# A change to a kernel

A Trainium2 kernel in raw Bass. Each change is traced through the code before it is run; then its result is given, and at the end why.

## The inputs

From the reference program:

~~~python
D_MODEL = 1024
BATCH = 1
SEQ = 256
DEPTH = 2
HEAD_DIM = 64
BLOCK = 128
A_Q_HEADS = 8
A_KV_HEADS = 2
A_WINDOW = 128
B_Q_HEADS = 8
B_KV_HEADS = 2
CMP_LEN = 32
CMP_STRIDE = 16
CMP_HIDDEN = 128
SLC_LEN = 64
N_SLC = 16
N_LOCAL_SLC = 2
B_WINDOW = 512
D_FF = 2816
CONV_WIDTH = 3
ROPE_THETA = 10000.0
EPS = 1e-6
TINY = 1e-30
A_WIDTH = A_Q_HEADS * HEAD_DIM
A_KV_WIDTH = A_KV_HEADS * HEAD_DIM
B_WIDTH = B_Q_HEADS * HEAD_DIM
B_KV_WIDTH = B_KV_HEADS * HEAD_DIM
N_NSA_GATES = 3 * B_Q_HEADS
IN_SIZES = (A_WIDTH, A_KV_WIDTH, A_KV_WIDTH,
            B_WIDTH, B_KV_WIDTH, B_KV_WIDTH, B_KV_WIDTH, B_KV_WIDTH, B_KV_WIDTH, B_KV_WIDTH,
            N_NSA_GATES, D_MODEL, D_MODEL)
IN_COLS = sum(IN_SIZES)
MIX_WIDTH = D_MODEL
ATTN_HEADS = 8
ATTN_HEAD_DIM = 64
ATTN_DIM = ATTN_HEADS * ATTN_HEAD_DIM
CONV_DIM = D_MODEL // 4
POOL_WINDOWS = (2, 4, 8, 16)
N_POOL_GROUPS = len(POOL_WINDOWS)
POOL_DIM = D_MODEL // 4
POOL_GD = POOL_DIM // N_POOL_GROUPS
Q_BLOCK = 128
def setup_inputs(seed=0):
    out = dict(first_inputs(seed))
    for name, value in second_inputs(seed + 1).items():
        if name != "x":
            out[name + "_2"] = value
    return out
def setup_inputs(seed=0):
    import zlib
    import numpy as np
    out = dict(_drawn_inputs(seed))
    spreads = {}
    factors = {'cmp_b1': 4.194, 'ffn_conv_b': 3.927, 'pool_scale_2': 4.378}
    for name, (base, spread) in spreads.items():
        noise = np.random.default_rng([zlib.crc32(name.encode()), seed]).standard_normal(out[name].shape)
        drawn = base * np.exp(spread * noise) if base else spread * noise
        out[name] = __import__('jax').numpy.asarray(drawn.astype(out[name].dtype))
    for name, factor in factors.items():
        out[name] = (out[name] * factor).astype(out[name].dtype)
    return out
~~~

## The kernel

This version passes the check below. Parts that the changes do not touch are left out, as marked.

~~~python
from contextlib import ExitStack
import numpy as np
import concourse.bass as bass
from concourse import mybir
F32 = mybir.dt.float32
F32R = mybir.dt.float32r
I32 = mybir.dt.int32
ALU = mybir.AluOpType
ACT = mybir.ActivationFunctionType
AX_X = mybir.AxisListType.X
ds = bass.ds
P = 128
S = 256
D = 1024
KD = D // P
DEPTH = 2
FF = 2816
KF = FF // P
HD = 64
# ... lines 20 to 22 left out
SCALE = HD ** -0.5
# ... lines 24 to 26 left out
RING, RAW = 4, 3
# ... lines 28 to 120 left out
PLAN = Plan()
PANELS = [0, 1, 2, 3, 4, 5, 9, 8, 7, 6]
# ... lines 123 to 131 left out
def build(nc, a, out):
# ... lines 133 to 143 left out
    hsA = sb("hsA", [P, KD, 2 * S], F32R)[0]
# ... lines 145 to 203 left out
    U2 = ws("U2", [P, 20, S])
    V2 = ws("V2", [P, 2, 512])
# ... lines 206 to 217 left out
    bank = [ctx.enter_context(nc.psum_tensor(f"bank{n}", [P, 512], F32)) for n in range(8)]
# ... lines 219 to 221 left out
    ident = C("ident")
    B1, PSC, CV2 = 0, 4, 8
    def sem(name):
        return ctx.enter_context(nc.semaphore(name))
# ... lines 226 to 232 left out
    sum_ready, low_ready, tile_out, pass_done = sem("sum_ready"), sem("low_ready"), sem("tile_out"), sem("pass_done")
# ... lines 234 to 241 left out
    vt_ready, vt_out = sem("vt_ready"), sem("vt_out")
# ... lines 243 to 252 left out
    stick_in = sem("stick_in")
# ... lines 254 to 260 left out
    def slot_free(eng, c):
        if c >= RING:
            kind, n = PLAN.free[c - RING]
            eng.wait_ge(sum_ready if kind == "sum" else pass_done, n)
# ... lines 265 to 303 left out
        return bank[EXTRA[t] if t in EXTRA else PLACED.get(t, t % 4)]
# ... lines 305 to 327 left out
    def _(sp):
# ... lines 329 to 354 left out
        def gate(L, j, c):
# ... lines 356 to 366 left out
        for L, p in enumerate(PLAN.one):
# ... lines 368 to 385 left out
            for kind, x, c, _ in p["branch"]:
                if kind == "gate":
                    gate(L, x, c)
                else:
                    d = raw[:, c % RAW, :].rearrange("p (b k n) -> p b k n", b=2, n=256)
                    load(c, [(d[:, b], a[nm][L, :, x * 256:x * 256 + 256].rearrange("(k p) n -> p k n", p=P))
                             for b, nm in enumerate(("w_branch_a", "w_branch_b"))])
            token_major(p["out"], a["w_out"][L])
            for j, (c, _) in enumerate(p["up"]):
# ... lines 395 to 398 left out
        for L, p in enumerate(PLAN.two):
            n = 2 * DEPTH + 3 * L
            def ffn(f, n_):
                for j, (c, _) in enumerate(p["up"][f]):
                    two(c, [a[nm][L, f, :, j * P:j * P + P] for nm in ("ffn_w_gate_2", "ffn_w_up_2")])
                    if j == 6:
                        gains(n_)
                token_major(p["down"][f], a["ffn_w_down_2"][L, f])
            ffn(0, n + 1)
            for s, (c, _) in enumerate(p["in"]):
                panel(c, a["w_in_2"][L], PANELS[s] * 256)
# ... lines 410 to 418 left out
    def _(act):
        seq = Seq(act, act_seq)
        cut, squares = [0], [0]
        def f(out_, in_, func, **kw):
            if func == ACT.Copy:
                return nc.scalar.activation(out_, in_, func, **kw)
            kw.setdefault("bias", 0.0)
            kw.setdefault("scale", 1.0)
            return nc.scalar.activation(out_, in_, func, **kw)
        def split_to(c, part=1):
            while cut[0] < min(2 * c + part + 1, 2 * PLAN.chunks):
                c_, part_ = cut[0] // 2, cut[0] % 2
                cut[0] += 1
                if part_ == 0:
                    act.wait_ge(landed[c_ % RAW], 32 * (c_ // RAW) + 32)
                    slot_free(act, c_)
                x, y = parts(c_)[part_]
                f(whi[c_ % RING][:, x:y], raw[:, c_ % RAW, x:y], ACT.Copy).then_inc(whi_ready, 1)
        def low_copy(t, n=S, scale=1.0):
            act.wait_ge(sum_ready, t + 1)
            if t in EXTRA:
                act.wait_ge(tile_out, t - 3)
            f(low[:, t % 4, 0:n], tile_bank(t)[:, n:2 * n], ACT.Copy, scale=scale).then_inc(low_ready, 1)
# ... lines 442 to 452 left out
        def rsqrt(n, th, which, factor):
# ... lines 454 to 456 left out
            seq.link(f(ns[:, th, k + 3:k + 4], ns[:, th, k + 1:k + 2], ACT.Ln, scale=factor / D, bias=ns[:, th, k + 2:k + 3]))
            f(ns[:, th, k + 3:k + 4], ns[:, th, k + 3:k + 4], ACT.Exp, scale=-0.5).then_inc(r_ready, 1)
        def norm(n, next_c):
            for th in range(2):
# ... lines 461 to 463 left out
                if th:
                    split_to(next_c + 1)
# ... lines 466 to 473 left out
                split_to(next_c)
                high(n, th)
                if th == 0:
                    split_to(next_c + 1, 0)
        def high(n, th):
            for dh in range(2):
                act.wait_ge(ht_ready, h_at(n, th, dh))
                hT = y_bank(th, dh)[:, :].rearrange("p (k t) -> p k t", t=P)
                f(hsA[:, 4 * dh:4 * dh + 4, th * P:th * P + P], hT, ACT.Copy).then_inc(hi_ready, 1)
        def token_major(n, tiles):
            stage = STAGES[n - 1]
            steps = len(stage["groups"])
            for i in range(steps - stage["skew"] + 1):
                split_to(stage["c"] + i + 3)
                if i == min(steps // 2, steps - stage["skew"]):
                    act.preload_act_table_set("natural_log_exp_and_others")
                    act.wait_ge(tile_out, tiles)
# ... lines 491 to 495 left out
        for th in range(2):
# ... lines 497 to 500 left out
            if th == 0:
                high(0, 0)
                split_to(0)
        split_to(1)
        high(0, 1)
        split_to(2)
        for t in range(2):
            low_copy(t)
        act.wait_ge(angles_ready, 1)
        f(sinT[:, :], ang[:, 3, :], ACT.Sin)
        f(cosT[:, :], ang[:, 3, :], ACT.Sin, scale=0.5).then_inc(tables_ready, 1)
        for L, p in enumerate(PLAN.one):
            n0, t0 = 2 * L, p["in"][0][1]
            in_cs = [c for c, _ in p["in"]] + [p[k][n][0] for n in range(2) for k in ("early", "cmp")]
            for c in range(12):
                early = L == 0 and c < 4
                if not early:
                    split_to(in_cs[c] + 3)
                if c in (7, 8):
                    n = c - 7
                    act.wait_ge(cmp_in, 2 * L + n + 1)
                    f(RH[:, n, :, 0:30], PB[:, n, 0:480].rearrange("p (k c) -> p k c", c=30), ACT.Copy).then_inc(cmp_hi, 1)
                if c in (9, 11):
                    low_copy(p["cmp"][c // 2 - 4][1], n=30)
                else:
                    t = p["early"][c // 2 - 4][1] if c > 7 else t0 + 2 * c
                    if t:
                        low_copy(t)
                        low_copy(t + 1)
                if early:
                    split_to(in_cs[c] + 3)
                if c == 3 and L == 0:
                    act.wait_ge(wg_in, 16 * DEPTH)
                    f(wgs[:, :, :, 0:24], wg[:, :, :, :], ACT.Copy).then_inc(wg_hi, 1)
                if c == 4:
                    act.wait_ge(gates_part, L + 1)
                    f(GS[:, :], bank[4][0:48, :], ACT.Copy).then_inc(gates_copied, 1)
                if c == 6:
                    act.wait_ge(gates_sum, L + 1)
                    f(gates[:, :, :], bank[4][:, 0:48].rearrange("p (b n) -> p b n", n=24), ACT.Sigmoid).then_inc(gates_ready, 1)
                if c == 4:
                    act.wait_ge(params_ready, 1)
                    for h in range(2):
                        ins = f(w2cur[:, h, :], w2all[:, L, 0, :], ACT.Copy)
                    ins.then_inc(cur_ready, 1)
                for n, (t, place) in enumerate(KEYS):
                    if t // 2 + 1 == c:
                        act.wait_ge(rope_done, 11 * L + ROPE.index(t) + 1)
                        f(KSW[HD:P, n, :], U1[0:HD, place, :], ACT.Copy)
                        f(KSW[0:HD, n, :], U1[HD:P, place, :], ACT.Copy).then_inc(kswap_done, 1)
                for n, t in enumerate(VALS):
                    if t // 2 + 1 == c:
                        act.wait_ge(vt_ready, 3 * L + n + 1)
                        f(V1[:, n, :, :], bank[5][:, 0:S].rearrange("p (b k) -> p b k", k=P), ACT.Copy).then_inc(vt_out, 1)
                if c in (9, 11):
                    n = c // 2 - 4
                    act.wait_ge(tile_out, p["cmp"][n][1] + 1)
# ... lines 558 to 560 left out
            low_copy(third)
            act.wait_ge(cmp_kv, L + 1)
            act.wait_ge(rope_done, 11 * L + len(ROPE))
            f(KC[:, :], bank[6][:, 0:30], ACT.Copy)
            f(VC[0:N_CMP, :, :], bank[6][0:N_CMP, P:2 * P].rearrange("p (g d) -> p g d", g=2), ACT.Copy).then_inc(cmp_kv_out, 1)
            split_to(p["early"][3][0] + 2)
            low_copy(third + 1)
            act.wait_ge(cmp_x, L + 1)
            f(PC[:, :, :, 0:N_CMP], PC[:, :, :, 0:N_CMP], ACT.Exp, scale=SCALE).then_inc(cmp_e, 1)
            done = len(MAPS) * L
            for i in range(len(MAPS) + SKEW + 3):
                if i in (1, 2):
                    low_copy(fourth + i - 1)
                if i in (2, 3):
                    for n in (2 * i - 4, 2 * i - 3):
                        act.wait_ge(cmp_t, 4 * L + n + 1)
                        f(PCT[0:N_CMP, n, :], bank[6 + n % 2][0:N_CMP, :], ACT.Copy).then_inc(cmp_t_out, 1)
                m = i - SKEW - 2
                if m == len(MAPS) - 1:
                    low_copy(p["fill"])
                if m in LAST_MAP:
# ... lines 582 to 584 left out
                    f(dst(0), src, ACT.Copy).then_inc(o_hi, 1)
                m = i - SKEW
                if m == len(MAPS) + 1:
                    low_copy(p["fill"] + 1)
                    split_to(p["early"][3][0] + 3)
                if 0 <= m < len(MAPS):
# ... lines 591 to 593 left out
                    f(PT[:, m % 2, :], bank[6 + m % 2][:, :], ACT.Copy).then_inc(pt_out, 1)
                if i < len(MAPS):
# ... lines 596 to 602 left out
                    for x in range(nh):
                        p_ = PB[:, i % RINGP, x * keys:(x + 1) * keys]
                        ins = f(p_, p_, ACT.Exp, bias=s_[:, 0, x:x + 1], scale=-1.0, accum_out=s_[:, 1, x:x + 1])
                    ins.then_inc(exp_ready, 1)
                if m == len(MAPS) - 1:
                    split_to(p["early"][3][0] + 3, 0)
# ... lines 609 to 611 left out
                    f(g_[:, n, :], g_[:, n, :], ACT.Sigmoid).then_inc(sg_ready, 1)
            for j in range(EARLY):
                if 0 < j < 3:
                    low_copy(p["fill"] + 1 + j)
                if j == 0:
                    act.wait_ge(tile_out, fourth + 2)
                sigmoids(j)
            def mixed_hi(x):
                for m in range(2):
                    j = 2 * x + m
# ... lines 622 to 632 stand in the diff
                    sigmoids(x)
                if n_ and p["branch"][n_ - 1][0] == "mix":
                    mixed_hi(p["branch"][n_ - 1][1])
            mixed_hi(3)
            nxt = token_major(n0 + 1, p["up"][0][1])
            norm(n0 + 1, nxt)
            act.preload_act_table_set("gelu_apprx_tanh_and_others")
            for j, (c, t) in enumerate(p["up"]):
                s = j % 2
                for n in range(2):
                    low_copy(t + n)
                    split_to(c + 3, n)
# ... lines 645 to 648 left out
                for n in range(2):
                    act.wait_ge(tile_out, t + n + 1)
# ... lines 651 to 653 left out
                    f(CB[:, s, n, :], UB[:, s, n, 2:S + 2], ACT.Identity,
                      scale=convT[:, 2, k:k + 1], bias=convT[:, 3, k:k + 1]).then_inc(c0_ready, 1)
            act.wait_ge(conv_ready, 44 * L + 2 * KF)
            f(CB[:, 1, 0, :], CB[:, 1, 0, :], ACT.Gelu_apprx_tanh).then_inc(act_ready, 1)
            nxt = token_major(n0 + 2, p["up"][-1][1] + 2)
            norm(n0 + 2, nxt)
        for L, p in enumerate(PLAN.two):
            n0 = 2 * DEPTH + 3 * L
            def ffn(k, n_):
                hid0 = KF * (DEPTH + 2 * L + k)
                act.preload_act_table_set("silu_and_others")
                for j, (c, t) in enumerate(p["up"][k]):
                    for n in range(2):
                        low_copy(t + n)
                    split_to(c + 3, 0)
                    act.wait_ge(tile_out, t + 1)
                    if j >= 2:
                        act.wait_ge(hid_ready, hid0 + j - 1)
                    f(CB[:, j % 2, 0, :], UB[:, j % 2, 0, 2:S + 2], ACT.Silu).then_inc(act_ready, 1)
                    split_to(c + 3, 1)
                nxt = token_major(n_, p["up"][k][-1][1] + 2)
                norm(n_, nxt)
            ffn(0, n0 + 1)
            if L == 0:
                f(identR[:, :], ident, ACT.Copy)
# ... lines 679 to 693 stand in the diff
                seq.link(f(s_, s_, ACT.Exp))
                f(s_, s_, ACT.Ln, bias=col[:, 1:2]).then_inc(ln_ready, 1)
            def sticks(h):
                act.wait_ge(cum_ready, 8 * L + h + 1)
                f(AB[:, h % 4, :], z_bank(h)[:, 0:384], ACT.Exp).then_inc(ab_ready, 1)
# ... lines 699 to 708 stand in the diff
            for h in (6, 7):
                sticks(h)
            for s in (2, 3):
                heads_hi(s)
            nxt = token_major(n0 + 2, p["up"][1][0][1])
            norm(n0 + 2, nxt)
            ffn(1, n0 + 3)
    @block.vector
    def _(dve):
        seq = Seq(dve, dve_seq)
        v = nc.vector
        cut = [0]
        def split_to(c, part=1):
            while cut[0] < min(2 * c + part + 1, 2 * PLAN.chunks):
                c_, part_ = cut[0] // 2, cut[0] % 2
                cut[0] += 1
                dve.wait_ge(whi_ready, cut[0])
                x, y = parts(c_)[part_]
                v.tensor_tensor(wlo[c_ % RING][:, x:y], raw[:, c_ % RAW, x:y], whi[c_ % RING][:, x:y].bitcast(F32), ALU.subtract)\
                    .then_inc(wlo_ready, 1)
        def tile_sum(t, dst, n=S, scale=1.0):
            b = t % 4
            dve.wait_ge(low_ready, t + 1)
            if scale == 1.0:
                v.tensor_tensor(dst, tile_bank(t)[:, 0:n], low[:, b, 0:n], ALU.add).then_inc(tile_out, 1)
            else:
                v.scalar_tensor_tensor(dst, tile_bank(t)[:, 0:n], scale, low[:, b, 0:n], ALU.mult, ALU.add).then_inc(tile_out, 1)
# ... lines 736 to 748 left out
        def norm(n, next_c):
            for th in range(2):
# ... lines 751 to 764 left out
                if th == 0:
                    split_to(next_c)
                lower(n, th)
            if n < LAST:
                split_to(next_c + 1)
        def scaled(n, th):
# ... lines 771 to 775 left out
            for dh in range(2):
                v.scalar_tensor_tensor(H[:, th, half(dh)], X[:, th, half(dh)], ns[:, th, 7:8],
                                       G2[:, half(dh)] if n else bank[6 + dh][:, :], ALU.mult, ALU.mult).then_inc(h_ready, 1)
        def lower(n, th):
            for dh in range(2):
                dve.wait_ge(hi_ready, h_at(n, th, dh))
                hi = hsA[:, 4 * dh:4 * dh + 4, th * P:th * P + P]
                v.tensor_tensor(hsA[:, 4 * dh:4 * dh + 4, S + th * P:S + th * P + P],
                                y_bank(th, dh)[:, :].rearrange("p (k t) -> p k t", t=P), hi.bitcast(F32), ALU.subtract)\
                    .then_inc(hs_ready, 1)
        def token_major(n):
            stage = STAGES[n - 1]
            steps = len(stage["groups"])
            for i in range(steps - stage["skew"] + 1):
                split_to(stage["c"] + i + 3)
# ... lines 791 to 814 left out
        split_to(0, 0)
        bias(0, 1, 1, 1.0)
        scaled(0, 1)
        split_to(0)
        turns()
        lower(0, 1)
        split_to(1)
        reduced(3)
        for t in range(2):
            tile_sum(t, U1[:, PLACE[t], :])
        split_to(2)
# ... lines 826 to 828 left out
        def parameters():
            dve.wait_ge(rows_t, 1)
            v.tensor_copy(vecT[:, :], bank[5][:, 0:20])
            for k in range(3):
                v.tensor_copy(convT[:, k, :], bank[5][:, (1 + k) * P:(1 + k) * P + 88])
            v.tensor_copy(convT[:, 3, :], bank[4][:, S:S + 88])
            seq.link(v.tensor_copy(posT[:, :], bank[4][:, S + P:S + 2 * P]))
# ... lines 836 to 838 left out
        for L, p in enumerate(PLAN.one):
            n0, t0 = 2 * L, p["in"][0][1]
            in_cs = [c for c, _ in p["in"]] + [p[k][n][0] for n in range(2) for k in ("early", "cmp")]
            def rope(r):
# ... lines 843 to 845 left out
                v.tensor_tensor(tm[:, r % 2, :], bank[6 + r % 2][:, 0:S], sinT[:, :], ALU.mult).then_inc(swap_used, 1)
# ... lines 847 to 849 left out
            def cmp_build(n):
                dve.wait_ge(tile_out, t0 + 10 + n + 1)
# ... lines 852 to 866 left out
            for c in range(12):
                early = L == 0 and c < 4
                if not early:
                    split_to(in_cs[c] + 3)
                if c in (7, 8):
                    cmp_lo(c - 7)
                if c < 8:
                    for t in (2 * c, 2 * c + 1):
                        if t0 + t >= 2:
                            tile_sum(t0 + t, U1[:, PLACE[t], :])
                elif c in (8, 10):
                    j = c // 2 - 4
                    for n in range(2):
                        tile_sum(p["early"][j][1] + n, gate_place(j)[:, n, :])
                else:
                    tile_sum(p["cmp"][c // 2 - 4][1], HC[:, c // 2 - 4, :], n=30)
# ... lines 883 to 888 left out
                for r, t in enumerate(ROPE):
                    if t // 2 + 1 == c:
                        rope(r)
                if early:
                    split_to(in_cs[c] + 3)
# ... lines 894 to 896 left out
            tile_sum(third, gate_place(2)[:, 0, :])
            split_to(p["early"][3][0] + 2)
            tile_sum(third + 1, gate_place(2)[:, 1, :])
            dve.wait_ge(gates_ready, L + 1)
            dve.wait_ge(cmp_z, L + 1)
            z = [bank[7 - 2 * par][:, 0:P].rearrange("p (b h c) -> p b h c", b=2, h=4) for par in range(2)]
# ... lines 903 to 914 left out
            gate = gates[:, :, :].rearrange("p b (h n) -> p (b h) n", n=3)
            def cmp_normalize():
# ... lines 917 to 920 left out
                seq.link(v.tensor_tensor(stc[:, 3, :], stc[:, 2, :], gate[:, :, 0], ALU.mult))
                v.tensor_tensor(rowsP, rowsP, per_row(3), ALU.mult).then_inc(cmp_p, 1)
            done = len(MAPS) * L
            for i in range(len(MAPS) + SKEW + 3):
                if i == 1:
                    cmp_normalize()
                if i in (2, 3):
                    tile_sum(fourth + i - 2, gate_place(3)[:, i - 2, :])
                if i < len(MAPS):
# ... lines 930 to 938 left out
                    for x in range(nh):
                        ins = v.tensor_tensor_reduce(PB[:, i % RINGP, x * keys:(x + 1) * keys], score_place(i, x, keys), m_, -SCALE,
# ... lines 941 to 959 left out
                if m == len(MAPS) - 1:
                    tile_sum(p["fill"], TA[:, 0, :])
                if m in LAST_MAP:
                    o = LAST_MAP.index(m)
                    dve.wait_ge(o_hi, 12 * L + o + 1)
                    dst, src = o_places(o)
                    v.tensor_tensor(dst(1), src, dst(0).bitcast(F32), ALU.subtract).then_inc(o_done, 1)
            def mixed_lo(x):
                for m in range(2):
                    j = 2 * x + m
# ... lines 970 to 976 stand in the diff
                        dve.wait_ge(mix_ready, 8 * L + x - 1)
                    for n in range(2):
                        tile_sum(t + n, gate_place(x)[:, n, :])
                    if n_ == 1:
                        split_to(c + 3)
                else:
                    if x:
                        dve.wait_ge(mix_ready, 8 * L + 2 * x)
# ... lines 985 to 992 stand in the diff
                    mixed_lo(p["branch"][n_ - 1][1])
            mixed_lo(3)
            nxt = token_major(n0 + 1)
            norm(n0 + 1, nxt)
            dve.wait_ge(ht_ready, h_at(n0 + 1, 1, 1))
            seq.link(v.memset(UB[:, :, :, 0:2], 0.0))
            def conv(j):
                y = CB[:, j % 2]
                for k in (1, 0):
                    for n in range(2):
# ... lines 1003 to 1014 left out
            for j, (c, t) in enumerate(p["up"]):
                if j:
                    conv(j - 1)
                for n in range(2):
                    if j >= 2:
                        dve.wait_ge(conv_ready, 44 * L + 2 * j - 2)
                    tile_sum(t + n, UB[:, j % 2, n, 2:S + 2])
                    split_to(c + 3, n)
            conv(KF - 1)
            nxt = token_major(n0 + 2)
            norm(n0 + 2, nxt)
        for L, p in enumerate(PLAN.two):
            n0 = 2 * DEPTH + 3 * L
            def ffn(k, n_):
                hid0 = KF * (DEPTH + 2 * L + k)
                for j, (c, t) in enumerate(p["up"][k]):
                    if j >= 2:
                        dve.wait_ge(hid_ready, hid0 + j - 1)
                    for n in range(2):
                        tile_sum(t + n, UB[:, j % 2, n, 2:S + 2])
                    split_to(c + 3)
# ... lines 1036 to 1045 stand in the diff
                    dve.wait_ge(cum_ready, 8 * L + h - 3)
                v.tensor_scalar(SP[:, h % 4, :], z_bank(h)[:, 0:384], Z_MAX, None, ALU.min).then_inc(min_ready, 1)
            def softplus(h):
                dve.wait_ge(ln_ready, 8 * L + h + 1)
                v.tensor_tensor(SP[:, h % 4, :], z_bank(h)[:, 0:384], SP[:, h % 4, :], ALU.max).then_inc(sp_ready, 1)
            def heads_lo(s):
                dve.wait_ge(stick_hi, 4 * L + s + 1)
                v.tensor_tensor(hsA[:, s, S:2 * S], bank[6 + s % 2][:, 0:S], hsA[:, s, 0:S].bitcast(F32), ALU.subtract)\
                    .then_inc(stick_done, 1)
            def pooled(n):
                dve.wait_ge(pool_sum, 2 * L + n + 1)
                k = PSC + 2 * L + n
# ... lines 1058 to 1070 stand in the diff
                if h == 5:
                    pooled(1)
                    heads_lo(0)
            for s in range(1, 4):
                heads_lo(s)
            nxt = token_major(n0 + 2)
            norm(n0 + 2, nxt)
            ffn(1, n0 + 3)
    @block.gpsimd
    def _(pool):
        seq = Seq(pool, pool_seq)
        g_ = nc.gpsimd
        def product(hid0, j, other, t=None):
# ... lines 1084 to 1086 left out
            if t is not None:
                pool.wait_ge(tile_out, t + 2)
# ... lines 1089 to 1100 left out
        for l in range(DEPTH):
# ... lines 1102 to 1105 left out
        for l in range(DEPTH):
            pin(wg[:, l, :, :], a["w_in"][l, :, GATE_COL:GA_COL].rearrange("(k p) n -> p k n", p=P), wg_in)
        pin(w2all[:, :, :, :], a["cmp_w2"].rearrange("l t p d -> p l t d"), params_in)
        for l in range(DEPTH):
# ... lines 1110 to 1116 left out
        for L, p in enumerate(PLAN.one):
            t0 = p["in"][0][1]
            for r, t in enumerate(ROPE):
                pool.wait_ge(tile_out, t0 + t + 1)
# ... lines 1121 to 1123 left out
            gate = gates[:, :, :].rearrange("p b (h n) -> p (b h) n", n=3)
            pool.wait_ge(gates_ready, L + 1)
            for m, (u, br) in enumerate(MAPS):
# ... lines 1127 to 1130 left out
                for x in range(nh):
                    p_ = PB[:, m % RINGP, x * keys:(x + 1) * keys]
                    at = 8 * qb + hs[0] + x
                    ins = g_.tensor_scalar(p_, p_, st[:, m % RINGP, 3, x:x + 1], gate[:, at:at + 1, br] if br else 1.0,
                                           ALU.mult, ALU.mult)
                ins.then_inc(probs_ready, 1)
            for j in range(KD):
# ... lines 1138 to 1140 left out
                pool.wait_ge(tile_out, p["mix_tile"][q] + mix_order(q).index((m, 1)) + 1)
# ... lines 1142 to 1149 left out
        for L, p in enumerate(PLAN.two):
            def ffn(k):
                for j, (_, t) in enumerate(p["up"][k]):
                    product(KF * (DEPTH + 2 * L + k), j, UB[:, j % 2, 1, 2:S + 2], t)
                pool.wait_ge(hid_ready, KF * (DEPTH + 2 * L + k + 1))
            ffn(0)
            pool.wait_ge(params_ready, 1)
            pool.wait_ge(tile_out, p["in"][6][1] + 2)
            seq.link(g_.memset(CU[:, :, 0:2], 0.0))
            seq.link(g_.memset(PS[:, :, 0:16], 0.0))
            for n in range(2):
                p_ = U2[:, 18 + n, :]
# ... lines 1162 to 1174 left out
            pool.wait_ge(tile_out, p["in"][8][1] + 2)
            for n in range(2):
                y, t = U2[:, 14 + n, :], U2[:, 16 + n, :]
# ... lines 1178 to 1186 left out
            pool.wait_ge(tile_out, p["in"][9][1] + 2)
            for n in range(2):
                x, y, dst = U2[:, 12 + n, :], U2[:, 14 + n, :], hsA[:, 4 + n, :]
                g_.tensor_tensor(U2[:, 16 + n, :], x, y, ALU.mult)
                seq.link(g_.tensor_tensor(dst[:, 0:S], x, y, ALU.mult))
                g_.tensor_tensor(dst[:, S:2 * S], U2[:, 16 + n, :], dst[:, 0:S].bitcast(F32), ALU.subtract).then_inc(sc_ready, 1)
# ... lines 1193 to 1195 left out
    def _(pe):
        mm = nc.tensor.matmul
        g32 = dict(skip_group_check=True)
        def chunk_here(c):
            pe.wait_ge(wlo_ready, 2 * c + 2)
        def tile(t, c, ks, beside=None, n=S):
            out_, slot = tile_bank(t), c % RING
            assert t not in EXTRA
            if t >= 4:
                pe.wait_ge(tile_out, t - 3)
            for x, (at, rhs) in enumerate(ks):
                def high():
                    return mm(out_[:, 0:2 * n], whi[slot][:, at:at + P], rhs[:, 0:2 * n], start=x == 0, stop=False, **g32)
                def lower():
                    return mm(out_[:, n:2 * n], wlo[slot][:, at:at + P], rhs[:, 0:n], start=False, stop=False, **g32)
                if x % 2:
                    lower()
                    ins = high()
                else:
                    high()
                    ins = lower()
                if x == len(ks) - 1:
                    ins.then_inc(sum_ready, 1)
                if beside is not None:
                    beside(x)
        def in_panel(m, k):
            return k * 256 + m * P
        def in_pair(m, k):
            return (m * KD + k) * P
        def two_tiles(ct, at):
            c, t = ct
            chunk_here(c)
            for m in range(2):
                tile(t + m, c, [(at(m, k), hsA[:, k, :]) for k in range(KD)])
        def transposes(n, th):
            for dh in range(2):
                pe.wait_ge(h_ready, h_at(n, th, dh))
                for x in range(4):
                    k = 4 * dh + x
                    ins = nc.tensor.transpose(y_bank(th, dh)[:, x * P:x * P + P], H[:, th, k * P:k * P + P], ident)
                ins.then_inc(ht_ready, 1)
        def enter(n, chunks, at):
            def both(k, th):
                return hsA[:, k, :].rearrange("p (x t) -> p x t", x=2)[:, :, th * P:th * P + P]
            for c, t in chunks:
                pe.wait_ge(whi_ready, 2 * c + 2)
                for dh in range(2):
                    pe.wait_ge(hs_ready, h_at(n, 0, dh))
                    for m in range(2):
                        if dh == 0 and t + m >= 4 and t + m not in EXTRA:
                            pe.wait_ge(tile_out, t + m - 3)
                        out_ = tile_bank(t + m)[:, :].rearrange("p (x t) -> p x t", x=2)[:, :, 0:P]
                        for k in range(4 * dh, 4 * dh + 4):
                            mm(out_, whi[c % RING][:, at(m, k):at(m, k) + P], both(k, 0), start=k == 0, stop=False, **g32)
                if n == 0 and t == 0:
                    transposes(0, 1)
            if n:
                transposes(n, 1)
            for j, (c, t) in enumerate(chunks):
                chunk_here(c)
                def upper(m, k):
                    out_ = tile_bank(t + m)[:, :].rearrange("p (x t) -> p x t", x=2)[:, :, P:2 * P]
                    return mm(out_, whi[c % RING][:, at(m, k):at(m, k) + P], both(k, 1), start=False, stop=j == 0 and k == KD - 1, **g32)
                def lower(m, k):
                    return mm(tile_bank(t + m)[:, S:2 * S], wlo[c % RING][:, at(m, k):at(m, k) + P], hsA[:, k, 0:S],
                              start=False, stop=j > 0 and k == KD - 1, **g32)
                for dh in range(2):
                    if j == 0:
                        pe.wait_ge(hi_ready, h_at(n, 1, dh))
                        for m in range(2):
                            for k in range(4 * dh, 4 * dh + 4):
                                lower(m, k)
                    pe.wait_ge(hs_ready, h_at(n, 1, dh))
                    for m in range(2):
                        for k in range(4 * dh, 4 * dh + 4):
                            ins = upper(m, k)
                            if j:
                                ins = lower(m, k)
                        if dh:
                            ins.then_inc(sum_ready, 1)
        def token_major(n, src, waits=None, insert=None, lead=None):
# ... lines 1277 to 1279 left out
            def products(i, th, ks=None):
# ... lines 1281 to 1283 left out
                for x, k in enumerate(mine):
# ... lines 1285 to 1293 left out
            for i in range(steps - skew):
                chunk_here(c0 + i)
# ... lines 1296 to 1301 left out
            for i in range(steps - skew, steps):
                chunk_here(c0 + i)
# ... lines 1304 to 1316 left out
        for dh in range(2):
            ins = mm(bank[6 + dh][:, :], ones[:, :], gain0[:, half(dh)], start=True, stop=True, **g32)
# ... lines 1319 to 1321 left out
        for L, p in enumerate(PLAN.one):
            n0, t0 = 2 * L, p["in"][0][1]
            def compress(n):
                c, t = p["cmp"][n]
                out_, slot = tile_bank(t), c % RING
                def product(m):
                    def of(x):
                        k = 8 * m + x
                        if k == 0:
                            chunk_here(c)
                            pe.wait_ge(tile_out, t - 3)
# ... lines 1333 to 1339 left out
            def early_tile(j, m, beside=None):
                c, t = p["early"][j]
                chunk_here(c)
                tile(t + m, c, [(in_pair(m, k), hsA[:, k, :]) for k in range(KD)], beside)
            first = 3 if THREE[n0] else 2
            for c in range(9):
                if c == 0:
                    enter(n0, p["in"][:first], in_panel)
                elif c == 8:
                    for m in range(2):
                        early_tile(0, m, compress(0)(m))
                elif c >= first:
                    two_tiles(p["in"][c], in_panel)
                if c == 4:
                    pe.wait_ge(wg_split, 1)
                    pe.wait_ge(params_ready, 1)
                    for k in range(KD):
                        ins = mm(bank[4][0:48, :], wgs[:, L, k, :], hsA[:, k, :], start=k == 0, stop=k == KD - 1, **g32)
                    ins.then_inc(gates_part, 1)
                if c == 5:
                    pe.wait_ge(gates_copied, L + 1)
                    for b in range(2):
                        g_ = bank[4][:, 24 * b:24 * b + 24]
# ... lines 1363 to 1367 left out
                if c == 2 and L == 0:
                    pe.wait_ge(rows_in, 16 * N_ROWS)
                    for r in range(6):
                        ins = nc.tensor.transpose(bank[5][:, r * P:r * P + P] if r < 4 else bank[4][:, (r - 2) * P:(r - 1) * P],
                                                  rows[:, r, :], ident)
                    ins.then_inc(rows_t, 1)
                for t in (2 * c - 2, 2 * c - 1):
                    if t in ROPE:
                        r = ROPE.index(t)
                        pe.wait_ge(tile_out, t0 + t + 1)
                        if r >= 2:
                            pe.wait_ge(swap_used, 11 * L + r - 1)
                        mm(bank[6 + r % 2][:, 0:S], C("swap"), U1[:, PLACE[t], :], start=True, stop=True, **g32)\
                            .then_inc(swap_ready, 1)
                    if t in VALS:
                        n = VALS.index(t)
                        pe.wait_ge(tile_out, t0 + t + 1)
                        if n:
                            pe.wait_ge(vt_out, 3 * L + n)
                        elif L == 0:
                            pe.wait_ge(params_ready, 1)
                        else:
                            pe.wait_ge(tile_out, t0 + 6)
                        for b in range(2):
                            ins = nc.tensor.transpose(bank[5][:, b * P:b * P + P], U1[:, PLACE[t], b * P:b * P + P], ident)
                        ins.then_inc(vt_ready, 1)
# ... lines 1394 to 1397 left out
            pe.wait_ge(vt_out, 3 * L + 3)
            pe.wait_ge(cur_ready, L + 1)
            pe.wait_ge(swap_used, 11 * L + len(ROPE))
            mm(bank[6][:, 0:30], w2cur[:, :, :].rearrange("p r d -> p (r d)"), HC[:, 0, :], start=True, stop=True, **g32)
            for g in range(2):
                ins = mm(bank[6][0:N_CMP, P + HD * g:P + HD * g + HD], HC[:, 1, N_CMP * g:N_CMP * g + N_CMP], w2all[:, L, 1, :],
# ... lines 1404 to 1408 left out
            for qb in range(2):
                for h in range(8):
                    r, at = HD * (h % 2), (4 * qb + h // 2) * 16
                    ins = mm(bank[7 - 2 * (h % 2)][:, at:at + N_CMP], U1[r:r + HD, QB + h // 2, qb * P:qb * P + P],
# ... lines 1413 to 1416 left out
            pe.wait_ge(tile_out, third + 2)
            done = len(MAPS) * L
            def mixed_tile(c, t, m, b):
                chunk_here(c)
                tile(t, c, [((4 * b + k) * 256 + m * P, hsB[:, 4 * b + k, :]) for k in range(4)])
            for i in range(len(MAPS) + SKEW + 1):
                if i < len(MAPS):
# ... lines 1424 to 1430 left out
                    for x, h in enumerate(hs):
# ... lines 1432 to 1438 left out
                if i in (2, 3):
                    pe.wait_ge(cmp_p, L + 1)
                    for n in (2 * i - 4, 2 * i - 3):
# ... lines 1442 to 1444 left out
                        for x in range(4):
                            ins = nc.tensor.transpose(bank[6 + n % 2][0:N_CMP, x * P:(x + 1) * P], PC[:, qb, 4 * g + x, 0:N_CMP], ident)
                        ins.then_inc(cmp_t, 1)
                m = i - SKEW
                if 0 <= m < len(MAPS):
# ... lines 1450 to 1456 left out
                    for kb in range(nk):
                        for x in range(nh):
                            ins = nc.tensor.transpose(bank[6 + m % 2][:, (kb * nh + x) * P:(kb * nh + x + 1) * P],
                                                      PB[:, m % RINGP, (x * nk + kb) * P:(x * nk + kb + 1) * P], ident)
                    ins.then_inc(pt_ready, 1)
                m = i - SKEW - 1
                if 0 <= m < len(MAPS):
# ... lines 1464 to 1469 left out
                    if m < 2:
                        pe.wait_ge(tile_out, fourth + 2)
# ... lines 1472 to 1475 left out
                    if br == 1:
                        x0 = (hs[0] - 4 * g) * P
                        for e in range(2):
                            mm(bank[2 + o % 2][HD * e:HD * e + HD, 0:n // 2], VC[0:N_CMP, g, :],
                               every_other(PCT[0:N_CMP, 2 * g + qb, x0:x0 + n], e), start=True, stop=False, **g32)
                    for kb in range(qb + 1):
                        for e in range(2):
                            ins = mm(bank[2 + o % 2][HD * e:HD * e + HD, 0:n // 2], V1[:, br, kb, HD * g:HD * g + HD],
# ... lines 1484 to 1493 left out
            for kind, x, c, t in p["branch"]:
                if kind == "gate":
                    two_tiles((c, t), in_pair)
                else:
                    for n, (m, b) in enumerate(mix_order(x)):
                        if x or b:
                            mixed_tile(c, t + n, m, b)
            token_major(n0 + 1, MS, lambda k: (mix_split, 8 * L + k + 1), 2)
            enter(n0 + 1, p["up"][:3], in_pair)
            for ct in p["up"][3:]:
                two_tiles(ct, in_pair)
            token_major(n0 + 2, hid, lambda k: (hid_ready, KF * L + k + 1), 2)
        for L, p in enumerate(PLAN.two):
            n0 = 2 * DEPTH + 3 * L
            def ffn(k, n_):
                enter(n_ - 1, p["up"][k][:3], in_pair)
                for ct in p["up"][k][3:]:
# ... lines 1511 to 1532 stand in the diff
                if s == 1:
                    pe.wait_ge(tile_out, p["in"][8][1] + 2)
                if s == 2:
                    pe.wait_ge(tile_out, p["in"][9][1] + 2)
                if s == 3:
                    pe.wait_ge(ab_ready, done + 3)
                for b_, q_, k_ in pair:
                    mm(b_[:, 0:S], k_[:, 0:P], q_, start=True, stop=False, **g32)
                for b_, q_, k_ in pair:
                    mm(b_[:, S:S + P], k_[:, P:S], q_[:, P:S], start=False, stop=False, **g32)
                for b_, _, _ in pair:
                    mm(b_[:, :].rearrange("p (x t) -> p x t", x=2)[:, :, 0:P], identR[:, :], stickR[:, :, :],
                       start=False, stop=False, **g32).then_inc(z_ready, 1)
            def sums(h):
                b_, s_ = z_bank(h), SP[:, h % 4, :]
                pe.wait_ge(sp_ready, done + h + 1)
                mm(b_[:, 0:S + P], C("ntri"), s_, start=False, stop=False, **g32)
                mm(b_[:, P:S], nones[:, :], s_[:, S:S + P], start=False, stop=True, **g32).then_inc(cum_ready, 1)
            def values(s):
                b_ = bank[6 + s % 2]
                pe.wait_ge(ab_ready, done + 2 * s + 2)
                if s == 1:
                    pe.wait_ge(side_done, 2 * L + 2)
                if s >= 2:
                    pe.wait_ge(stick_done, 4 * L + s - 1)
                for e in range(2):
                    h = 2 * s + e
                    mm(b_[HD * e:HD * e + HD, 0:S], V2[:, 0, h * HD:h * HD + HD], AB[:, h % 4, 0:S], start=True, stop=False, **g32)
                for e in range(2):
                    h = 2 * s + e
# ... lines 1563 to 1577 stand in the diff
            sums(5)
            values(1)
            sums(6)
            def last_heads(out_products):
                out_products([4, 5])
                sums(7)
                values(2)
                out_products([6, 7])
                values(3)
                pe.wait_ge(stick_done, 4 * L + 3)
            def ready(k):
                return (stick_done, 4 * L + k + 1) if k < 4 else (sc_ready, 2 * L + k - 3) if k < 6 else (side_done, 2 * L + k - 5)
            token_major(n0 + 2, hsA, ready, 2, last_heads)
            ffn(1, n0 + 3)
# ... lines 1592 to 1598 left out
def kernel(**inputs):
# ... lines 1600 to 1604 left out
    handles = {n: nc.dram_tensor(f"in_{n}", v.shape, mybir.dt.from_np(v.dtype), kind="ExternalInput").ap()
               for n, v in arrays.items()}
    out = nc.dram_tensor("result", (1, S, D), F32, kind="ExternalOutput").ap()
# ... lines 1608 to 1610 left out
~~~

## The check

Each version is built for the chip and then run in the instruction-level simulator with its race detector on. The run must end, and the outputs must be finite and agree with the reference within bounds. A version can fail by a data race, a semaphore race, a deadlock, NaN or inf, wrong values, a read of memory that it has not written, or a refusal by the build. The simulator fills memory that was never written with NaN and refuses most reads of bytes that still belong to an earlier tile.

## Change 1, to the kernel above

~~~diff
--- before.py
+++ after.py
@@ -622,11 +622,13 @@
                     act.wait_ge(mix_ready, 8 * L + j + 1)
                     f(MS[:, j, 0:S], MX[:, m, :], ACT.Copy).then_inc(mix_hi, 1)
             for n_, (kind, x, c, t) in enumerate(p["branch"]):
-                if n_ != 1:
+                if kind == "gate" and n_ != 1:
                     split_to(c + 3)
                 for n in range(2 if kind == "gate" else 4 if n_ else 0):
                     low_copy(t + n)
-                if n_ == 1:
+                    if kind == "mix" and n == 1:
+                        split_to(c + 3)
+                if n_ < 2:
                     split_to(c + 3)
                 if kind == "gate":
                     act.wait_ge(tile_out, t + 2)
@@ -679,15 +681,6 @@
                 for x in range(2):
                     ins = f(stickR[:, x, :], C("stick"), ACT.Copy)
                 ins.then_inc(stick_in, 1)
-            for n, (c, t) in enumerate(p["in"]):
-                split_to(c + 3)
-                for k in range(2):
-                    low_copy(t + k, scale=SCALE if n < 2 else 1.0)
-                for q in range(4):
-                    if (8 + q) // 2 + 1 == n:
-                        act.wait_ge(vt_ready, 3 * DEPTH + 4 * L + q + 1)
-                        f(V2[:, :, q * P:(q + 1) * P], bank[6 + q % 2][:, 0:S].rearrange("p (b k) -> p b k", k=P), ACT.Copy)\
-                            .then_inc(vt_out, 1)
             def logs(h):
                 s_ = SP[:, h % 4, :]
                 act.wait_ge(min_ready, 8 * L + h + 1)
@@ -699,10 +692,24 @@
             def heads_hi(s):
                 act.wait_ge(stick_pv, 4 * L + s + 1)
                 f(hsA[:, s, 0:S], bank[6 + s % 2][:, 0:S], ACT.Copy).then_inc(stick_hi, 1)
-            for h in range(0, 8):
+            for n, (c, t) in enumerate(p["in"]):
+                if n < 9:
+                    split_to(c + 3)
+                for k in range(2):
+                    if n == 9:
+                        logs(2 * k)
+                    low_copy(t + k, scale=SCALE if n < 2 else 1.0)
+                    if n == 9 and k == 0:
+                        logs(1)
+                        sticks(0)
+                for q in range(4):
+                    if (8 + q) // 2 + 1 == n:
+                        act.wait_ge(vt_ready, 3 * DEPTH + 4 * L + q + 1)
+                        f(V2[:, :, q * P:(q + 1) * P], bank[6 + q % 2][:, 0:S].rearrange("p (b k) -> p b k", k=P), ACT.Copy)\
+                            .then_inc(vt_out, 1)
+            for h in range(3, 8):
                 logs(h)
-                if h >= 2:
-                    sticks(h - 2)
+                sticks(h - 2)
                 if h == 5:
                     heads_hi(0)
             heads_hi(1)
@@ -970,7 +977,7 @@
                     dve.wait_ge(mix_hi, 8 * L + j + 1)
                     v.tensor_tensor(MS[:, j, S:2 * S], MX[:, m, :], MS[:, j, 0:S].bitcast(F32), ALU.subtract).then_inc(mix_split, 1)
             for n_, (kind, x, c, t) in enumerate(p["branch"]):
-                if n_ > 1:
+                if kind == "gate" and n_ > 1:
                     split_to(c + 3)
                 if kind == "gate":
                     if x >= EARLY + 2:
@@ -985,8 +992,8 @@
                     for n, (m, b) in enumerate(mix_order(x)):
                         if x or n:
                             tile_sum(t + n, TA[:, 2 * m + b, :])
-                        if x == 0 and n == 1:
-                            split_to(c + 2)
+                        if n == 1:
+                            split_to(c + 3 if x else c + 2)
                     if x == 0:
                         split_to(c + 3)
                 if n_ and p["branch"][n_ - 1][0] == "mix":
@@ -1036,10 +1043,6 @@
                 nxt = token_major(n_)
                 norm(n_, nxt)
             ffn(0, n0 + 1)
-            for n, (c, t) in enumerate(p["in"]):
-                split_to(c + 3)
-                for k in range(2):
-                    tile_sum(t + k, U2[:, 2 * PANELS[n] + k, :], scale=SCALE if n < 2 else 1.0)
             def clamped(h):
                 dve.wait_ge(z_ready, 8 * L + h + 1)
                 if h >= 4:
@@ -1058,13 +1061,25 @@
                 seq.link(v.tensor_scalar(hsA[:, 6 + n, 0:S], pooled_place(n), vecT[:, k:k + 1], 1.0, ALU.mult, ALU.mult))
                 v.scalar_tensor_tensor(hsA[:, 6 + n, S:2 * S], pooled_place(n), vecT[:, k:k + 1],
                                        hsA[:, 6 + n, 0:S].bitcast(F32), ALU.mult, ALU.subtract).then_inc(side_done, 1)
-            for h in range(3):
-                clamped(h)
-            for h in range(8):
+            for n, (c, t) in enumerate(p["in"]):
+                if n < 9:
+                    split_to(c + 3)
+                for k in range(2):
+                    if n == 9 and k == 0:
+                        clamped(0)
+                        clamped(1)
+                    if n == 9 and k == 1:
+                        softplus(0)
+                        clamped(2)
+                        clamped(3)
+                        softplus(1)
+                        softplus(2)
+                    tile_sum(t + k, U2[:, 2 * PANELS[n] + k, :], scale=SCALE if n < 2 else 1.0)
+            for h in range(3, 8):
                 softplus(h)
-                if h + 3 < 6:
-                    clamped(h + 3)
                 if h == 3:
+                    clamped(4)
+                    clamped(5)
                     pooled(0)
                 if h in (4, 5):
                     clamped(h + 2)
@@ -1511,22 +1526,7 @@
                     two_tiles(ct, in_pair)
                 token_major(n_, hid, lambda k_: (hid_ready, KF * (DEPTH + 2 * L + k) + k_ + 1), 2)
             ffn(0, n0 + 1)
-            for n, ct in enumerate(p["in"]):
-                if n == 0:
-                    enter(n0 + 1, p["in"][:3], in_panel)
-                elif n > 2:
-                    two_tiles(ct, in_panel)
-                for q in range(4):
-                    if (8 + q) // 2 + 1 == n:
-                        pe.wait_ge(tile_out, p["in"][0][1] + 8 + q + 1)
-                        if q >= 2:
-                            pe.wait_ge(vt_out, 3 * DEPTH + 4 * L + q - 1)
-                        for b in range(2):
-                            ins = nc.tensor.transpose(bank[6 + q % 2][:, b * P:b * P + P], U2[:, 8 + q, b * P:b * P + P], ident)
-                        ins.then_inc(vt_ready, 1)
             done = 8 * L
-            if L == 0:
-                pe.wait_ge(stick_in, 1)
             def logits(s):
                 pair = [(z_bank(h), U2[HD * (h % 2):HD * (h % 2) + HD, s, :], U2[HD * (h % 2):HD * (h % 2) + HD, 4 + s, :])
                         for h in (2 * s, 2 * s + 1)]
@@ -1563,15 +1563,37 @@
                     ins = mm(b_[HD * e:HD * e + HD, P:S], V2[:, 1, h * HD:h * HD + HD], AB[:, h % 4, S:S + P],
                              start=False, stop=True, **g32)
                 ins.then_inc(stick_pv, 1)
-            logits(0)
-            logits(1)
+            for n, ct in enumerate(p["in"]):
+                if n == 0:
+                    enter(n0 + 1, p["in"][:3], in_panel)
+                elif n == 9:
+                    c, t = ct
+                    if L == 0:
+                        pe.wait_ge(stick_in, 1)
+                    logits(0)
+                    chunk_here(c)
+                    tile(t, c, [(in_panel(0, k), hsA[:, k, :]) for k in range(KD)])
+                    logits(1)
+                    sums(0)
+                    tile(t + 1, c, [(in_panel(1, k), hsA[:, k, :]) for k in range(KD)])
+                    sums(1)
+                elif n > 2:
+                    two_tiles(ct, in_panel)
+                for q in range(4):
+                    if (8 + q) // 2 + 1 == n:
+                        pe.wait_ge(tile_out, p["in"][0][1] + 8 + q + 1)
+                        if q >= 2:
+                            pe.wait_ge(vt_out, 3 * DEPTH + 4 * L + q - 1)
+                        for b in range(2):
+                            ins = nc.tensor.transpose(bank[6 + q % 2][:, b * P:b * P + P], U2[:, 8 + q, b * P:b * P + P], ident)
+                        ins.then_inc(vt_ready, 1)
             pe.wait_ge(vt_out, 3 * DEPTH + 4 * L + 4)
             for n in range(2):
                 pe.wait_ge(pool_in, 2 * L + n + 1)
                 mm(pooled_place(n), poolw[:, L, n, :], U2[:, 18 + n, :], start=True, stop=True, **g32).then_inc(pool_sum, 1)
             logits(2)
-            for h in range(4):
-                sums(h)
+            sums(2)
+            sums(3)
             values(0)
             logits(3)
             sums(4)
~~~

### Trace

1. Hunks in order.
 - ACT branch: `split_to(c + 3)` for a "mix" chunk moves from before its copies to after `low_copy(t + 1)`. Touches `whi`, `whi_ready`.
 - ACT two-phase: the `p["in"]` loop moves below the `logs`/`sticks`/`heads_hi` definitions. At n == 9 it interleaves `logs(0..2)` and `sticks(0)`, and its split is dropped.
 - DVE branch: the mix split moves after the second `tile_sum`.
 - DVE two-phase: the `in` loop moves down. n == 9 interleaves `clamped(0..3)` and `softplus(0..2)`; the later loop starts at 3.
 - PE: the `in` loop moves below `values`. n == 9 interleaves `logits(0)`, `logits(1)`, `sums(0)`, `sums(1)` with two tiles. `pe.wait_ge(stick_in, 1)` moves along; `sums(2)`, `sums(3)` remain after `logits(2)`.

2. Branch, ACT. At n_ = 0 the old code split at the top. A mix there has zero low copies, so `if n_ < 2: split_to(c + 3)` issues the same split at the same place. A gate at n_ = 1 still splits after its copies; a gate at n_ >= 2 still splits first. A later mix runs low_copy(t), low_copy(t+1), split, low_copy(t+2), low_copy(t+3). Can PE starve for the late chunk? Tiles t..t+3 use chunk c only, and chunks up to c+2 were split in earlier trips. The split of c+3 waits for slot (c+3)%4, that of chunk c-1, whose sums precede PE's work on c. It also waits for raw slot (c+3)%3, that of chunk c, whose low part is already made. No cycle forms.

3. Branch, DVE. For x > 0: `tile_sum` n = 0, n = 1, then `split_to(c + 3 if x else c + 2)`, which waits `whi_ready`. ACT reaches its split after low_copy(t+1), which needs only PE's sum t+1. That tile may wait for `tile_out` t-2, from an earlier trip. For x = 0, c+2 then c+3 is as before. Both engines agree.

4. Names on the moved code. `logs`, `sticks`, `clamped`, `softplus`, `logits` and `sums` are all defined above the new call sites, and `done = 8 * L` stands before the PE loop. `logs(2 * k)` gives logs(0) and logs(2); with logs(1) between and `range(3, 8)` after, each head occurs once, in order. clamped: 0, 1 | 2, 3 | 4, 5 at h = 3 | 6, 7. softplus: 0 | 1, 2 | 3..7. sums: 0, 1, 2, 3, 4 and on. sticks: 0, then h-2 = 1..5, then 6, 7. Each count matches the `8 * L + h + 1` thresholds.

5. Does n == 9 deadlock? Follow L = 0, with t the panel's first tile.
 - PE issues `logits(0)`: z_ready 2. Then chunk c, already split at n = 6 (c6+3 = c9).
 - DVE: clamped(0), clamped(1) give min_ready 2, then tile_sum(t) waits low_ready t+1.
 - ACT: logs(0) needs min_ready 1. low_copy(t) needs PE's first tile, which waits only `tile_out` t-3. Then logs(1).
 - DVE: tile_sum(t), then softplus(0) on ln_ready 1: sp_ready 1.
 - PE: `logits(1)` waits `p["in"][8][1] + 2` = t, met by the previous panel. z_ready 4. `sums(0)` on sp_ready 1: cum_ready 1. Then tile t+1.
 - ACT: sticks(0) on cum_ready 1, logs(2) on min_ready 3 from clamped(2), which needs z_ready 3. Then low_copy(t+1).
 - DVE: clamped(2), clamped(3), softplus(1), softplus(2) on ln_ready 3, tile_sum(t+1).
 - PE: `sums(1)` on sp_ready 2.
 Every wait is met by an instruction reachable without it.

6. After the loop. `logits(2)` waits tile_out t+2, met. `sums(2)` has sp_ready 3. `sums(3)` needs softplus(3), which needs logs(3), the first of ACT's `range(3, 8)`. `values(0)` needs ab_ready 2: sticks(1) on cum_ready 2. `logits(3)` needs ab_ready 3: sticks(2) follows logs(4), which needs clamped(4) (z_ready 5, cum_ready 1), issued right after softplus(3). `pooled(0)` now follows clamped(5), as before. PE's `pool_in` wait depends on GpSimd, whose printed waits are not on the stick products.

7. PSUM banks. Could the earlier logits land in a bank still used by the last panel's tiles? The `z_bank` definition is left out. The retained wait in `logits(1)` for panel 8's sums and in `logits(2)` for panel 9's sums fits heads 2-3 in the banks of tiles t-2, t-1 and heads 4-5 in those of t, t+1. Under t % 4 those pairs are disjoint. `logits(0)` has no such wait, which fits banks outside 0..3; bank[6] and bank[7] serve `values`, leaving 4 and 5. An EXTRA tile of `enter` sitting there was summed long before, because PE waits `tile_out` t0+14 for tile t0+17. One L advances 88 + 20 = 108 tiles, a multiple of 4, so the residues repeat. The Trainium skill states that a `first_mm` matmul clears bits only in its own 2 KiB bank and quadrants, so the open z groups survive `tile`'s starts elsewhere.

8. Operands of the early logits. `logits(0)` reads U2 places 0 and 4, `logits(1)` places 1 and 5: panels 0 and 2, tiles t0, t0+1, t0+4, t0+5. The tile_out t0+14 wait covers them. `identR` and `stickR` are covered by the `stick_in` wait, now before logits(0), and ACT writes them before its own loop. Places 2, 6, 3, 7 are older than panel 9.

9. SP and AB. SP[3] is written by clamped(3) before any reuse; clamped(4) reuses SP[0] only after cum_ready 1. `sums(h)` writes its bank after `sp_ready`, when DVE has read it; `sticks` reads after `cum_ready`. In panel 9, `low[:, t % 4]` is rewritten only after PE passed tile_out t-3, so DVE has read it. Where `ws` places SP and AB is left out.

10. Dropped split at n == 9. n = 8 already splits to c8+3 = c9+2. The next `split_to` is in `token_major`. ACT reaches it only after `heads_hi(3)`, which needs `values(3)` inside `last_heads`. Does PE need c9+3 first? w_out is four panel-sized chunks, c9+1..c9+4. `last_heads` does products [4, 5] and [6, 7] around `values(2)` and `values(3)`, two pairs that fit the first chunk. The group order and the call site of `lead` are left out; the printed shape closes this.

11. Weighing. No cycle, missing wait or miscount appears in the printed lines. The riskiest new access is `logits(1)` writing PSUM while panel 9 is in flight, closed by `pe.wait_ge(tile_out, p["in"][8][1] + 2)`. The next risk is the deferred c9+3 split. The forecast is that the version should pass.

Verdict before the run: it passes the check (chance of passing: 85 in 100).

### Result

The version passed the check. It also gave the right result on a Trainium2 chip.

## Why change 1 passed

A near version deadlocked:

~~~text
DeadlockException: Deadlock detected!
simulate(): machine quiescent with 34 timeline(s) still parked — deadlock:
  core 0 I-15947: parked on SemWait { wait: SyncWait { sync_type: semaphore, id: 187, ant_name: Some("stick_in"), wait_mode: sem_ge_imm, wait_value: Some(1), wait_reg: None }, receive_overhead_ns: 12 }
  core 0 I-3287: parked on SemWait { wait: SyncWait { sync_type: semaphore, id: 135, ant_name: Some("ht_ready"), wait_mode: sem_ge_imm, wait_value: Some(23), wait_reg: None }, receive_overhead_ns: 8 }
[cut]
~~~

From that version to this one:

~~~diff
--- before.py
+++ after.py
@@ -1528,6 +1528,4 @@
             ffn(0, n0 + 1)
             done = 8 * L
-            if L == 0:
-                pe.wait_ge(stick_in, 1)
             def logits(s):
                 pair = [(z_bank(h), U2[HD * (h % 2):HD * (h % 2) + HD, s, :], U2[HD * (h % 2):HD * (h % 2) + HD, 4 + s, :])
@@ -1571,4 +1569,6 @@
                 elif n == 9:
                     c, t = ct
+                    if L == 0:
+                        pe.wait_ge(stick_in, 1)
                     logits(0)
                     chunk_here(c)
~~~

The place that could break most easily is where PE waits for `stick_in`. ACT raises `stick_in` only after `ffn(0, n0 + 1)`, and that call ends in `norm(n0 + 1, …)`. Inside the norm, `high(n, 1)` waits for `ht_ready`, which PE raises in `transposes(n, 1)`, called from `enter(n0 + 1, p["in"][:3], in_panel)`.

The near version has `pe.wait_ge(stick_in, 1)` right after `done = 8 * L`, before the loop that calls `enter`. PE then waits for ACT while ACT waits for PE. The message shows both ends: one instruction parked on `stick_in` at 1, another on `ht_ready` at 23. `transposes` adds two per call and there are two calls per norm, so norms 0 to 4 give 20. 23 is then norm 5, second half, first increment, with `n0 + 1` = 5 at L = 0. `h_at` is left out, and the message names no engine, so placing 23 in ACT's `high(5, 1)` is likely.

In this version the wait stands at `n == 9`, after `enter` and before `logits(0)`, whose matmuls read `identR` and `stickR`. The kernel before the change had it after the whole loop. The rule comes from the code's in-order engine streams: a wait must not precede the instruction that its own signaller needs. The message confirms it.

The trace in hindsight. The forecast was right. The deciding work is step 5's walk of panel 9, with step 8, which sees that the `stick_in` wait precedes `logits(0)`. Neither asks whether that wait could stand too early, ahead of `enter`, so the near version's cycle was not examined; the trace's reasons cover it only in part.

Recounted: z_ready 2 and 4, cum_ready 1 before `sticks(0)`, 88 + 20 = 108 tiles per layer, and c8+3 = c9+2 all hold.

Step 7's bank assignment rests on the left-out `z_bank`. Step 10's product order and step 9's placement of SP and AB also rest on left-out lines. The pass settles for the simulator that these neither collide nor deadlock; the right result on the chip was reported too.

To carry over. When a one-time wait moves along with a block that is hoisted into a loop, list what the signalling engine must finish first, and check that the waiting engine issues its part of that work before the wait, as `enter` here precedes the `stick_in` wait.
